# A change to a kernel

A Trainium2 kernel in raw Bass. Each change is traced through the code before it is run; then its result is given, and at the end why.

## The inputs

From the reference program:

~~~python
D_MODEL = 1024
BATCH = 1
SEQ = 512
DEPTH = 1
RWKV_HEAD = 64
D_RWKV = D_MODEL // 2
N_RWKV_HEADS = D_RWKV // RWKV_HEAD
DECAY_LORA = 64
AAA_LORA = 64
GATE_LORA = 160
LN_X_EPS = 64e-5
D_CONV = D_MODEL // 2
CONV_WIDTH = 3
N_MEM = 256
N_XHEADS = 4
XHEAD_DIM = D_MODEL // N_XHEADS
D_FF = 4 * D_MODEL
RMS_EPS = 1e-6
SPLITS = (D_RWKV, D_RWKV, D_RWKV, DECAY_LORA, AAA_LORA, GATE_LORA,
          D_CONV, D_CONV, D_CONV,
          D_MODEL, D_MODEL)
D_IN = sum(SPLITS)
RWKV_COLS = 3 * D_RWKV + DECAY_LORA + AAA_LORA + GATE_LORA
HEAD_DIM = 64
N_Q_HEADS = 8
N_KV_HEADS = 2
GQ = N_Q_HEADS // N_KV_HEADS
WINDOW = 128
BLOCK = 128
ROPE_THETA = 10000.0
D_A = N_Q_HEADS * HEAD_DIM
D_KV = N_KV_HEADS * HEAD_DIM
CHUNK = 128
N_GROUPS = 4
D_B = D_MODEL // 2
GROUP_W = D_B // N_GROUPS
EPS = 1e-6
NEG = -1e30
SPLIT_SIZES = [D_A, D_KV, D_KV, D_A,
               D_B, D_B, D_B,
               2 * D_MODEL]
SPLIT_IDX = [int(s) for s in np.cumsum(SPLIT_SIZES)[:-1]]
def setup_inputs(seed=0):
    out = dict(first_inputs(seed))
    for name, value in second_inputs(seed + 1).items():
        if name != "x":
            out[name + "_2"] = value
    return out
def setup_inputs(seed=0):
    import zlib
    import numpy as np
    out = dict(_drawn_inputs(seed))
    spreads = {}
    factors = {'b_gate': 8.0,
     'w_lora_w': 8.0,
     'a0': 5.54,
     'k_k': 4.368,
     'k_a': 3.78,
     'ln_x_w': 3.972,
     'ln_x_b': 8.0,
     'norm_xattn': 8.0,
     'norm_mem': 7.122,
     'g_post_2': 4.049,
     'sinks_2': 8.0,
     'ln_v_g_2': 7.999,
     'ln_v_b_2': 34.478,
     'b_s_2': 2.737,
     'norm_mlp': 3.776}
    for name, (base, spread) in spreads.items():
        noise = np.random.default_rng([zlib.crc32(name.encode()), seed]).standard_normal(out[name].shape)
        drawn = base * np.exp(spread * noise) if base else spread * noise
        out[name] = __import__('jax').numpy.asarray(drawn.astype(out[name].dtype))
    for name, factor in factors.items():
        out[name] = (out[name] * factor).astype(out[name].dtype)
    return out
~~~

## The kernel

This version passes the check below. Parts that the changes do not touch are left out, as marked.

~~~python
import concourse.bass as bass
from concourse import mybir
from concourse.alu_op_type import AluOpType as ALU
import numpy as np
F32, F32R, I32 = mybir.dt.float32, mybir.dt.float32r, mybir.dt.int32
ACT = mybir.ActivationFunctionType
AX = mybir.AxisListType
S = 512
D = 1024
NP = 128
KT = D // NP
N_MEM = 256
HEADS, HD = 8, 64
HALF = D // 2
FT = HALF // NP
L = 64
NC = S // L
XH, XD = 4, 256
XS = XD ** -0.5
EPS = 1e-6
LNX_EPS = 64e-5
DECAY = float(np.exp(np.float32(-0.5)))
NEG = -1e30
TB = S * 4
N_RW = 15
# ... lines 26 to 29 left out
VECS = [("norm_mix", 8), ("b_gate", 16), ("mu", 15), ("a0", 4), ("k_k", 4), ("k_a", 4), ("r_k", 4),
# ... lines 31 to 33 left out
COL = {}
_n = 0
for _name, _w in VECS:
    COL[_name] = _n
    _n += _w
N_VEC = _n
LEVELS = [1, 2, 4, 8, 16, 32]
MATS = [("ident", 128), ("mean", 128), ("head_sum", 128), ("cumsum", 128), ("chunk_mask", 128),
        ("rotate", 128), ("causal", 128), ("eye", 64)] + [(f"level{s}", 64) for s in LEVELS]
MAT = {}
# ... lines 44 to 47 left out
N_MAT = _n
# ... lines 49 to 66 left out
def window_masks():
    q, j = np.arange(128)[:, None], np.arange(256)[None, :]
    rel = q + 128 - j
    ok = (rel >= 0) & (rel < 128)
    first = ok & (j >= 128)
    return np.concatenate([np.where(first, 0.0, NEG), np.where(ok, 0.0, NEG)], axis=1).astype(np.float32)
SEGMENTS = [("rw", N_RW), ("wkv", 24), ("gate", 4), ("merge", KT), ("mix", KT), ("kv", 2 * KT), ("q", KT), ("xo", KT),
# ... lines 74 to 76 left out
PANELS = [(name, m) for name, count in SEGMENTS for m in range(count)]
FIRST = {name: PANELS.index((name, 0)) for name, _ in SEGMENTS}
N_PANELS = len(PANELS)
TWO = ("merge", "merge2")
W = 3
K_HIGH, K_LOW = 5, 6
ADA_AT = ("down0", "down1")
def ada_part(name, m):
    return KT // 2 * ADA_AT.index(name) + m // 2
OPERAND = {name: 8 * n for n, name in enumerate(
    ("x", "merge", "mix", "q", "xo", "mlp", "hid0", "hid1", "hid2", "hid3", "x4", "merge2", "out2"))}
NEEDS = {"rw": "x", "merge": "merge", "mix": "mix", "q": "q", "xo": "xo", "up0": "mlp", "down0": "hid0",
         "down1": "hid1", "down2": "hid2", "down3": "hid3", "qkv": "x4", "merge2": "merge2", "out2": "out2"}
CLEAR = {"pad": 2, "mix": 3, "xo": 4, "x3": 5, "x3_gained": 6, "kd": 8, "out2": 9}
RW = (12, 13, 14, 0, 4, 8, 1, 5, 9, 2, 6, 10, 3, 7, 11)
RW_ALONE, RW_LORA = 4, 8
F_START, F_NORM, F_AB, F_X, F_SOLVE, F_Z, F_CHAIN, F_TAIL, F_TAIL2 = 4, 6, 4, 4, 1, 2, 1, 3, 5
F_RW = (N_RW - RW_LORA) * KT
F_WKV = (F_RW + 24 * KT) // FT
F_WKV_END = F_WKV - (F_START + F_NORM + F_AB + F_X + 10 * F_SOLVE + 2 * F_Z + 2 * NC * F_CHAIN + 1 + F_TAIL + F_TAIL2)
F2_MAX, F2_SOFTMAX, F2_OUT, F2_LAST = 8, 10, 3, 14
F2_MID = 16 * KT - 2 - 4 * (F2_MAX + F2_SOFTMAX + F2_OUT) - F2_LAST
class Panels:
    def __init__(self, begin, step, end):
        self.begin, self.step, self.end, self.i, self.k = begin, step, end, 0, 0
    def steps(self, count):
        for _ in range(count):
            if self.k == 0:
                self.begin(self.i)
            self.step(self.i, self.k)
            self.k += 1
            if self.k == KT:
                self.leave()
    def multiply(self):
        self.begin(self.i)
        for k in range(KT):
            self.step(self.i, k)
    def leave(self):
        self.end(self.i)
        self.i, self.k = self.i + 1, 0
    def to(self, name):
        assert self.k == 0
        while self.i < (FIRST[name] if name else N_PANELS):
            self.steps(KT)
def build(nc, x_in, mem_in, panels, ada_w, vec_in, mat_in, win_in, lora_in, pos_in, sink_in, ws_in,
          lnv_in, bs_in, out):
    at = [(nc.sbuf_base + 31) // 32 * 32]
    def region(nbytes):
        a = at[0]
        at[0] += (nbytes + 31) // 32 * 32
        assert at[0] <= nc.sbuf_usable_end, f"sbuf {at[0]}"
        return a
    def place(name, shape, offset, dt=F32):
        return nc.alloc_sbuf_tensor_at(name, shape, dt, offset=offset)
    r_x, r_opA, r_opB = region(KT * TB), region(2 * KT * TB), region(2 * KT * TB + 32)
    r_w = region(6 * KT * NP * 4)
    r_p = region(N_IN2 * TB)
    r_rstd, r_pad, r_tmp, r_sq, r_acc = region(TB), region(2 * (S + 8) * 4), region(2 * TB), region(2 * TB), region(TB)
    r_mat, r_vec = region(N_MAT * 4), region(N_VEC * 4)
    r_col = region(64 * 4)
    r_pb, r_st = region(NC * (L + 1) * 4), region(3 * L * 4)
    xT = place("xT", [NP, KT, S], r_x)
    opA = [place(f"opA_{p}", [NP, KT, S], r_opA + n * KT * TB, F32R) for n, p in enumerate(("hi", "lo"))]
    opB = [place(f"opB_{p}", [NP, KT, S], r_opB + n * KT * TB, F32R) for n, p in enumerate(("hi", "lo"))]
    WB = KT * NP * 4
# ... lines 142 to 144 left out
    P = place("P", [NP, N_IN2, S], r_p)
# ... lines 146 to 151 left out
    mats = place("mats", [NP, N_MAT], r_mat)
    vecs = place("vecs", [NP, N_VEC], r_vec)
    cols = place("cols", [NP, 64], r_col)
    adac, gain2, gate2, silc, gain3 = (cols[:, a:b] for a, b in ((0, 24), (24, 32), (32, 40), (40, 48), (48, 56)))
# ... lines 156 to 160 left out
    XSQ = GATE0 + 4
# ... lines 162 to 166 left out
    AR = place("AR", [NP, NC, 2 * L], r_x)
    BKt = place("BK_t", [NP, NC, NP], r_x + 4096)
    GT = place("GT", [NP, NC, 2, 2 * L], r_x + 8192)
    kk, t_b, kp, pinv = (place(f"work{n}", [NP, S], r_x + 8192 + n * TB) for n in range(4))
    BK = place("BK", [NP, NC, 2 * L], r_sg)
    At = place("A_t", [NP, NC, L], r_sg)
    UV = place("UV", [NP, NC, NP], r_sg + 4096)
    X = place("X", [NP, NC, L], r_p + 12 * TB)
    XT = place("XT", [NP, NC, L], r_p + 13 * TB)
    Yt = place("Y", [NP, NC, L], r_p + 14 * TB)
    Z = place("Z", [NP, NC, L], r_p + (GATE0 + 3 * FT - 1) * TB)
    WT = place("WT", [NP, NC, L], r_acc)
    ABT = place("ABT", [NP, NC, L], r_sq)
# ... lines 180 to 184 left out
    HH = [(0, 64), (64, 128)]
# ... lines 186 to 196 left out
    AW = 3 * D
    ada_sum = place("ada_sum", [NP, AW], r_p)
# ... lines 199 to 219 left out
    bank = [nc.alloc_psum_tensor(f"bank{b}", [NP, S], F32) for b in range(8)]
    def mat(name):
        a, w = MAT[name]
        return mats[:, a:a + w]
    def vec(name, m=0):
        c = m + COL[name]
        return vecs[:, c:c + 1]
    def c8(ap):
        return ap.rearrange("p (c l) -> p c l", c=NC)
    def wide(name, n):
        a, w = MAT[name]
        return mats[:, a:a + w].unsqueeze(1).broadcast_to([NP, n, w])
    def tiled(ap):
        return ap.rearrange("(k p) n -> p k n", p=NP)
    def gate_tile(g):
        return GATE0 + g if g < 3 * FT else g - 3 * FT
    sem = nc.alloc_semaphore
# ... lines 237 to 244 left out
    def left_before(i):
        return i // 2
    def left_after(i):
        return i // 2 + 1
# ... lines 249 to 276 left out
    u_mm, u_a, u_v, sp_done, s_mm, st_done, o_mm = (sem("u_multiplied"), sem("u_head0"), sem("u_head1"),
                                                    sem("state_scaled"), sem("state_product"), sem("state_made"),
                                                    sem("output_multiplied"))
    y1_done, ysum_mm, y2_done, y3_done, y6_done, y7_done, y8_done, y9_done = (
        sem("y_out"), sem("y_summed"), sem("y_centred"), sem("y_squared"), sem("y_normed"), sem("y_affine"),
        sem("y_bonus"), sem("y_gated"))
    merge_sum = sem("merge_summed")
    vt_mm, vt_done, score_mm, max_done, negmax, exp_done, rec_done, prob_done = (
        sem("v_mem_turned"), sem("v_mem_copied"), sem("scores_multiplied"), sem("scores_max"), sem("scores_negmax"),
        sem("scores_exp"), sem("exp_reciprocal"), sem("probs_made"))
    turn_mm, pt_a, pt_v, weigh_mm = sem("probs_turned"), sem("probs_t_act"), sem("probs_t_vector"), sem("heads_weighed")
    silu_c, ada_step, ada_mm, ada_cols, hid_done = (sem("silu_c"), sem("ada_step"), sem("ada_multiplied"),
                                                    sem("ada_columns"), sem("hidden_squared"))
    tok_mm, tok_var, tok_root, tok_rec, tok_wide, tok_spread, scaled_done = (
        sem("token_sums"), sem("token_variance"), sem("token_root"), sem("token_reciprocal"), sem("token_wide"),
        sem("token_spread"), sem("x4_scaled"))
    angle_step, trig_done, rot_mm, rope_pool, rope_sin, rope_done = (
        sem("angle_step"), sem("sine"), sem("rotated"), sem("rope_cosine"), sem("rope_sine"), sem("rope_made"))
    silu_half = sem("silu_sigmoid")
    assert N_PANELS == panels.shape[0], (N_PANELS, panels.shape)
    sink_done, bn_step, ws_mm, ws_done, vn_v, vn_g, uz_done, sv_mm, sv_step = (
        sem("sinks_spread"), sem("batch_norm_step"), sem("w_s_turned"), sem("w_s_masked"), sem("v_normed_vector"),
        sem("v_normed_pool"), sem("uz_made"), sem("gating_multiplied"), sem("gating_step"))
    last_add, last_add_v = sem("last_sum_pool"), sem("last_sum_vector")
    swa_copy = sem("v2_copied")
    def tensor_program():
        pe = nc.tensor
        def mm(o, lhsT, rhs, start=True, stop=True):
            return pe.matmul(o, lhsT, rhs, start=start, stop=stop, skip_group_check=True)
        def turn(o, i):
            return pe.transpose(o, i, mat("ident"))
        def begin(i):
            pe.wait_ge(lo_made, i + 1)
            if i >= 2:
                pe.wait_ge(left[i % 2], left_before(i))
        def step(i, k):
            name, m = PANELS[i]
            j = i % 2
            two = name in TWO
            if m == 0 and name in NEEDS:
                pe.wait_ge(op_lo, OPERAND[NEEDS[name]] + k + 1)
            if name == "kv" and m == 0:
                pe.wait_ge(mem_lo, k + 1)
            hi, lo = memo if name == "kv" else opB if name in ("mix", "xo", "merge2") or name[:4] == "down" else opA
            n = N_MEM if name == "kv" else S
            o = bank[2 + j if two and k >= KT // 2 else j][:, 0:n]
            first, end = k % (KT // 2 if two else KT) == 0, (k + 1) % (KT // 2 if two else KT) == 0
            w = i % W
            mm(o, w_hi[w][:, k, :], hi[:, k, 0:n], first, False)
            mm(o, w_hi[w][:, k, :], lo[:, k, 0:n], False, False)
            ins = mm(o, w_lo[w][:, k, :], hi[:, k, 0:n], False, end)
            if k == KT - 1:
                ins.then_inc(multiplied, 1)
        p = Panels(begin, step, lambda i: None)
        def mean(sums, n):
            mm(bank[7][:, 0:n], mat("mean"), sums[:, 0:n]).then_inc(mean_done, 1)
        def token_sums(sums, dst):
            for q in range(S // NP):
                ins = mm(dst[:, q:q + 1], sums[:, q * NP:(q + 1) * NP], mat("mean")[:, 0:1])
            ins.then_inc(tok_mm, 1)
        def token_spread(wide_, ps, n):
            pe.wait_ge(tok_wide, n)
            for q in range(S // NP):
                ins = turn(ps[:, q * NP:(q + 1) * NP], wide_[:, q * NP:(q + 1) * NP])
            ins.then_inc(tok_spread, 1)
        p.multiply()
        pe.wait_ge(sum_v, 4)
        pe.wait_ge(summed, 2)
        mm(bank[7][:, :], mat("mean"), P[:, XSQ, :], True, False)
        mm(bank[7][:, :], mat("mean"), P[:, XSQ + 5, :], False, True).then_inc(mean_done, 1)
        p.leave()
        p.steps((RW_ALONE - 1) * KT)
        def decay(t):
            if t >= 2:
                pe.wait_ge(sg_done, t - 1)
            mm(bank[2 + t % 2][:, :], th[:, t * NP:(t + 1) * NP], lw[:, :]).then_inc(lora_mm, 1)
        def rate(f):
            if f >= 2:
                pe.wait_ge(a_done, f - 1)
            mm(bank[4 + f % 2][:, :], la[64:128, f * NP:(f + 1) * NP], P[64:128, 12, :]).then_inc(lora_mm, 1)
        def out_gate(f):
            if f >= 2:
                pe.wait_ge(g_done, f - 1)
            mm(bank[6 + f % 2][:, :], lg[0][:, f * NP:(f + 1) * NP], P[:, 13, :], True, False)
            mm(bank[6 + f % 2][:, :], lg[1][:, f * NP:(f + 1) * NP], P[0:32, 14, :], False, True).then_inc(lora_mm, 1)
        def decay_sums(f):
            if f >= 2:
                pe.wait_ge(cum_done, f - 1)
            for t in range(FT):
                ins = mm(bank[2 + f % 2][:, t * NP:(t + 1) * NP], sg[:, t, f * NP:(f + 1) * NP], mat("cumsum"))
            ins.then_inc(lora_mm, 1)
# ... lines 368 to 396 left out
        def head_columns(sq_in, sums_ps):
            for q in range(S // NP):
                ins = mm(sums_ps[:, 2 * q:2 * q + 2], sq_in[:, q * NP:(q + 1) * NP], mat("head_sum")[:, 0:NP:HD])
            ins.then_inc(col_mm, 1)
        def head_spread(src, ps, n):
            pe.wait_ge(col_wide, n)
            for q in range(S // NP):
                ins = turn(ps[:, q * NP:(q + 1) * NP], src[:, q * NP:(q + 1) * NP])
            ins.then_inc(col_spread, 1)
        for f in range(FT):
# ... lines 407 to 425 left out
            pe.wait_ge(bo1_done, f + 1)
            mm(bank[2][:, :], mat("head_sum"), t_b[:, :]).then_inc(bo_mm, 1)
            pe.wait_ge(ar2_done, f + 1)
            pe.wait_ge(b3_done, f + 1)
# ... lines 430 to 521 left out
            pe.wait_ge(y1_done, f + 1)
            mm(bank[2][:, :], mat("head_sum"), y[:, :]).then_inc(ysum_mm, 1)
            p.steps(F_TAIL)
            pe.wait_ge(y3_done, f + 1)
# ... lines 526 to 549 left out
        def scores(h):
            for half in range(2):
                if h >= 2:
                    pe.wait_ge(exp_done, 4 * (h - 2) + 2 * half + 2)
                for q in range(2):
                    t = 2 * half + q
                    for d in range(2):
                        ins = mm(bank[2 * (h % 2) + half][:, q * N_MEM:(q + 1) * N_MEM],
                                 qT[:, 2 * h + d, t * NP:(t + 1) * NP], kvT[:, 2 * h + d, :], d == 0, d == 1)
                ins.then_inc(score_mm, 1)
# ... lines 560 to 568 left out
                    ins = turn(bank[4 + mt][:, t * NP:(t + 1) * NP], ex[n][:, t, mt * NP:(mt + 1) * NP])
                ins.then_inc(turn_mm, 1)
            if h + 2 < XH:
                scores(h + 2)
            pe.wait_ge(pt_v, h + 1)
            pe.wait_ge(pt_a, h + 1)
            for d in range(2):
                if h:
                    pe.wait_ge(op_lo, OPERAND["xo"] + 2 * (h - 1) + d + 1)
                for mt in range(2):
                    c = h * XD + d * NP
                    ins = mm(bank[6 + d][:, :], vtm[:, mt, c:c + NP], pT[n][:, mt, :], mt == 0, mt == 1)
                ins.then_inc(weigh_mm, 1)
        p.to("up0")
        p.multiply()
        pe.wait_ge(summed, 2 + 2 * KT)
        mean(acc, S)
        p.leave()
        p.to("down3")
        pe.wait_ge(ada_step, KT)
        for c in range(24):
            ins = mm(bank[6][:, c:c + 1], ada_sum[:, c * NP:(c + 1) * NP], mat("mean")[:, 0:1])
        ins.then_inc(ada_mm, 1)
        p.to("qkv")
        pe.wait_ge(summed, 2 + 3 * KT)
        token_sums(acc, bank[7])
        pe.wait_ge(summed2, KT)
        token_sums(acc2, bank[6])
        token_spread(rstd, bank[5], 1)
        p.multiply()
        token_spread(r1, bank[6], 2)
        p.leave()
        p.to("za")
        def rotate(n, t):
            if n >= 2:
                pe.wait_ge(rope_sin, n - 1)
            mm(bank[6 + n % 2][:, :], mat("rotate"), P[:, t, :]).then_inc(rot_mm, 1)
        p.multiply()
        for i in range(FIRST["ub"] - 2, FIRST["ub"]):
            pe.wait_ge(left[i % 2], left_after(i))
        rotate(0, KD2)
        rotate(1, KD2 + 1)
        rotate(2, 0)
        p.leave()
        p.to("zb")
        p.multiply()
        for t in range(1, 4):
            rotate(2 + t, t)
        pe.wait_ge(rope_sin, 5)
        for n in range(4):
# ... lines 619 to 680 left out
    def scalar_program():
        ac = nc.scalar
        def act(o, i, f, **kw):
            return ac.activation(o, i, f, **kw)
        def load(s, o, i):
            ac.dma_start(o, i).then_inc(s, 16)
# ... lines 687 to 695 left out
        def high(i):
            w = i % W
            ac.wait_ge(raw_here[w], 16 * (i // W + 1))
            act(w_hi[w][:, :, :], w_raw[w][:, :, :], ACT.Copy).then_inc(hi_made, 1)
        def step(i, k):
            if k == K_HIGH and i + 2 < N_PANELS:
                high(i + 2)
        def square_parts(name, m, base, src, j, gain):
            act(opA[0][:, m, :], src, ACT.Copy, scale=gain).then_inc(op_hi, 1)
            if base + m >= 4:
                ac.wait_ge(summed, base + m - 1)
            act(sq[j][:, :], src, ACT.Square).then_inc(squared, 1)
        def gate(i, g):
            j = i % 2
            ac.wait_ge(left[j], left_after(i))
            act(P[:, gate_tile(g), :], tmp[j][:, :], ACT.Sigmoid, bias=vec("b_gate", g)).then_inc(gate_done, 1)
        def end(i):
            name, m = PANELS[i]
            j = i % 2
            if name == "wkv" and m % 6 >= 3:
                gate(i, 3 * (m // 6) + m % 6 - 3)
            elif name == "gate":
                gate(i, 12 + m)
            elif name in ("merge", "merge2"):
                base = 0 if name == "merge" else KT
                ac.wait_ge(merge_sum, base + m + 1)
                act((opB if name == "merge" else opA)[0][:, m, :], tmp[j][:, :], ACT.Copy).then_inc(op_hi, 1)
            elif name in ("mix", "xo"):
                ac.wait_ge(left[j], left_after(i))
                square_parts(name, m, 2 + (0 if name == "mix" else KT), xT[:, m, :], j,
                             vec("norm_xattn" if name == "mix" else "norm_mlp", m))
            elif name[:2] == "up":
                ac.wait_ge(left[j], left_after(i))
                act(opB[0][:, m, :], tmp[j][:, :], ACT.Square).then_inc(op_hi, 1)
            elif name == "down3":
                ac.wait_ge(left[j], left_after(i))
                if m >= 2:
                    ac.wait_ge(summed, 2 + 2 * KT + m - 1)
                act(sq[j][:, :], xT[:, m, :], ACT.Square).then_inc(squared, 1)
                if m >= 2:
                    ac.wait_ge(summed2, m - 1)
                act(tmp[j][:, :], xT[:, m, :], ACT.Square, scale=vec("norm_final", m)).then_inc(squared, 1)
            elif name in ("ub", "vb"):
                ac.wait_ge(multiplied, i + 1)
                act(P[:, (UB if name == "ub" else VB) + m, :], bank[j][:, :], ACT.Gelu).then_inc(left[j], 1)
            elif name in ("za", "zb"):
                ac.wait_ge(multiplied, i + 1)
                if m >= 2 or name == "zb":
                    ac.wait_ge(left[j], left_before(i))
                act(tmp[j][:, :], bank[j][:, :], ACT.Sigmoid).then_inc(silu_half, 1)
            elif name == "gates2":
                ac.wait_ge(multiplied, i + 1)
                if m == 12:
                    ac.wait_ge(weigh_mm, 2 * XH + 4)
                act(P[:, G2 + m, :], bank[j][:, :], ACT.Sigmoid).then_inc(left[j], 1)
            elif name == "out2":
                ac.wait_ge(multiplied, i + 1)
                if m >= 2:
                    ac.wait_ge(summed, 2 + 3 * KT + m - 1)
                act(sq[j][:, :], bank[j][:, :], ACT.Square).then_inc(squared, 1)
        p = Panels(lambda i: None, step, end)
        def root(v, n):
            ac.wait_ge(var_done, n)
            act(v, v, ACT.Sqrt).then_inc(root_done, 1)
        def head_root(n):
            ac.wait_ge(col_var, n)
            act(head_cols, head_cols, ACT.Sqrt).then_inc(col_root, 1)
        high(0)
        for k in range(KT):
            ac.wait_ge(x_here[k // 2], 16)
            act(opA[0][:, k, :], xT[:, k, :], ACT.Copy, scale=vec("norm_mix", k)).then_inc(op_hi, 1)
        high(1)
        p.multiply()
        for k in (0, 5, 1, 2, 6, 3, 7, 4):
            act(P[:, XSQ + k, :], xT[:, k, :], ACT.Square).then_inc(squared, 1)
        root(rstd[:, :], 1)
        p.leave()
# ... lines 773 to 779 left out
        def decay(t):
            ac.wait_ge(lora_mm, t + 1)
            act(sg[:, t, :], bank[2 + t % 2][:, :], ACT.Sigmoid).then_inc(sg_done, 1)
        def rate(f):
            ac.wait_ge(lora_mm, FT + f + 1)
            act(aa[:, f, :], bank[4 + f % 2][:, :], ACT.Sigmoid, bias=vec("a0", f)).then_inc(a_done, 1)
        decay(0)
        decay(1)
# ... lines 788 to 797 left out
        for f in range(FT):
# ... lines 799 to 839 left out
            ac.wait_ge(y6_done, f + 1)
            act(y[:, :], y[:, :], ACT.Identity, scale=vec("ln_x_w", f), bias=vec("ln_x_b", f)).then_inc(y7_done, 1)
            p.steps(F_WKV_END)
        load(x_again, xT[:, :, :], tiled(x_in))
# ... lines 844 to 853 left out
        def memory_parts(ms):
            ac.wait_ge(mem_here, 16)
            for m in ms:
                act(memo[0][:, m, :], memT[:, m, :], ACT.Copy, scale=vec("norm_mem", m)).then_inc(mem_hi, 1)
                if m >= 4:
                    ac.wait_ge(mem_summed, m - 2)
                act(mem_sq[m % 4][:, :], memT[:, m, :], ACT.Square).then_inc(mem_squared, 1)
# ... lines 861 to 882 left out
        def exps(h):
            n, e = h % 2, ex[h % 2]
            nm, su = stat[n][:, 4:8], stat[n][:, 8:12]
            ac.wait_ge(negmax, h + 1)
            if h >= 2:
                ac.wait_ge(turn_mm, 2 * (h - 2) + 2)
            for t in range(4):
                b = 2 * n + t // 2
                act(e[:, t, :], bank[b][:, (t % 2) * N_MEM:(t % 2 + 1) * N_MEM], ACT.Exp, bias=nm[:, t:t + 1],
                    scale=XS, accum_out=su[:, t:t + 1]).then_inc(exp_done, 1)
# ... lines 893 to 904 left out
        p.to("up0")
        act(silc, vecs[:, COL["c"]:COL["c"] + 8], ACT.Sigmoid).then_inc(silu_c, 1)
        p.multiply()
        root(rstd[:, :], 4)
        p.leave()
        p.to("qkv")
        def token_root(v, n):
            ac.wait_ge(tok_var, n)
            act(v, v, ACT.Sqrt).then_inc(tok_root, 1)
        token_root(head_cols, 2)
        for k in range(KT):
            ac.wait_ge(scaled_done, k + 1)
            act(opA[0][:, k, :], tmp[k % 2][:, :], ACT.Identity, bias=adac[:, k:k + 1]).then_inc(op_hi, 1)
        p.to("ub")
        load(pos_here, posi[:, :], pos_in)
        ac.wait_ge(tok_spread, 2)
        load(sink_here, sinkb[:, :], sink_in)
        load(sink_here, wm[:, :], win_in)
        def sine(dst, n):
            ac.wait_ge(angle_step, n)
            act(dst[:, :], dst[:, :], ACT.Sin).then_inc(trig_done, 1)
# ... lines 926 to 973 left out
    def gpsimd_program():
        gp = nc.gpsimd
        def tt(o, a, b, op):
            return gp.tensor_tensor(o, a, b, op)
        def load(s, o, i):
            gp.dma_start(o, i).then_inc(s, 16)
        for q in (1, 3):
            load(x_here[q], xT[:, 2 * q:2 * q + 2, :], tiled(x_in)[:, 2 * q:2 * q + 2, :])
        for j in range(2):
            gp.memset(pad[j][:, 0:1], 0.0).then_inc(cleared, 1)
        def accumulate(to, part, squares, sums, n):
            gp.wait_ge(squares[0], squares[1])
            gp.wait_ge(sums, n - 1)
            tt(to, to, part, ALU.add).then_inc(sums, 1)
        def end(i):
            name, m = PANELS[i]
            j = i % 2
            if name == "rw":
                gp.wait_ge(left[j], left_after(i))
                if m == 0:
                    gp.wait_ge(cleared, CLEAR["pad"])
                tt(tmp[j][:, :], pad[j][:, 0:S], pad[j][:, 1:S + 1], ALU.subtract).then_inc(shifted, 1)
            elif name in ("merge", "merge2"):
                gp.wait_ge(left[j], left_after(i))
                tt(tmp[j][:, :], tmp[j][:, :], sq[j][:, :], ALU.add).then_inc(merge_sum, 1)
            elif name in ("mix", "xo", "out2"):
                n = {"mix": 0, "xo": KT, "out2": 3 * KT}[name] + m
                if m == 0:
                    gp.wait_ge(cleared, CLEAR[name])
                accumulate(acc[:, :], sq[j][:, :], (squared, KT + n + 1 + (KT if name == "out2" else 0)), summed, 3 + n)
            elif name in ADA_AT and m % 2:
                k = ada_part(name, m)
                if k + 2 < KT:
                    gp.wait_ge(ada_step, k + 1)
                    load(ada_rows[k % 2], ada_in[k % 2][:, :], ada_w[(k + 2) * NP:(k + 3) * NP, :])
            elif name == "down3":
                if m == 0:
                    gp.wait_ge(cleared, CLEAR["x3_gained"])
                accumulate(acc[:, :], sq[j][:, :], (squared, 3 * KT + 2 * m + 1), summed, 3 + 2 * KT + m)
                accumulate(acc2[:, :], tmp[j][:, :], (squared, 3 * KT + 2 * m + 2), summed2, 1 + m)
# ... lines 1014 to 1044 left out
        def memory_sums(ms):
            for m in ms:
                accumulate(mem_sum[:, :], mem_sq[m % 4][:, :], (mem_squared, m + 1), mem_summed, m + 2)
# ... lines 1048 to 1075 left out
        def rope(n, dst, t):
            gp.wait_ge(rot_mm, n + 1)
            if n == 0:
                gp.wait_ge(trig_done, 2)
            tt(dst, P[:, t, :], cosT[:, :], ALU.mult).then_inc(rope_pool, 1)
# ... lines 1081 to 1109 left out
        for n, k in enumerate((0, 2, 4)):
            gp.wait_ge(sv_step, 12 + k + 1)
            tt(xT[:, k, :], xT[:, k, :], P[:, k, :], ALU.add).then_inc(last_add, 1)
    def vector_program():
        ve = nc.vector
        def tt(o, a, b, op):
            return ve.tensor_tensor(o, a, b, op)
        def ts(o, a, s1, op0, s2=None, op1=None):
            if op1 is None:
                return ve.tensor_scalar(o, a, s1, None, op0)
            return ve.tensor_scalar(o, a, s1, s2, op0, op1)
        def stt(o, a, s, b, op0, op1):
            return ve.scalar_tensor_tensor(o, a, s, b, op0, op1)
        def low(i):
            w = i % W
            ve.wait_ge(hi_made, i + 1)
            tt(w_lo[w][:, :, :], w_raw[w][:, :, :], w_hi[w][:, :, :].bitcast(F32), ALU.subtract).then_inc(lo_made, 1)
        def modulation(k):
            ve.wait_ge(ada_rows[k % 2], 16 * (k // 2 + 1))
            if k == 0:
                ve.wait_ge(silu_c, 2)
                ts(ada_sum[:, :], ada_in[0][:, :], silc[:, 0:1], ALU.mult).then_inc(ada_step, 1)
            else:
                ve.wait_ge(ada_step, k)
                stt(ada_sum[:, :], ada_in[k % 2][:, :], silc[:, k:k + 1], ada_sum[:, :], ALU.mult,
                    ALU.add).then_inc(ada_step, 1)
        def step(i, k):
            if k == K_LOW and i + 2 < N_PANELS:
                low(i + 2)
            name, m = PANELS[i]
            if k == KT - 1 and name in ADA_AT and m % 2:
                modulation(ada_part(name, m))
        def low_part(op, m, src, n):
            ve.wait_ge(op_hi, n)
            tt(op[1][:, m, :], src, op[0][:, m, :].bitcast(F32), ALU.subtract).then_inc(op_lo, 1)
        def low_gained(op, m, src, gain, n):
            ve.wait_ge(op_hi, n)
            stt(op[1][:, m, :], src, gain, op[0][:, m, :].bitcast(F32), ALU.mult, ALU.subtract).then_inc(op_lo, 1)
        def end(i):
            name, m = PANELS[i]
# ... lines 1150 to 1153 left out
            if name == "rw":
                tt(pad[j][:, 1:S + 1], ps, rstd[:, :], ALU.mult).then_inc(left[j], 1)
                ve.wait_ge(shifted, m + 1)
                stt(P[:, RW[m], :], tmp[j][:, :], vec("mu", RW[m]), pad[j][:, 1:S + 1], ALU.mult, ALU.add).then_inc(rw_done, 1)
            elif name == "wkv":
                f, e = divmod(m, 6)
# ... lines 1160 to 1166 left out
            elif name == "gate":
# ... lines 1168 to 1173 left out
                ve.wait_ge(conv_done, 5 * m + 1)
                ts(cc, u[:, 0:S], vec("conv_w", m), ALU.mult).then_inc(conv_done, 1)
                ve.wait_ge(conv_done, 5 * m + 2)
                stt(cc, u[:, 1:S + 1], vec("conv_w", 4 + m), cc, ALU.mult, ALU.add).then_inc(conv_done, 1)
                ve.wait_ge(conv_done, 5 * m + 3)
                stt(cc, u[:, 2:S + 2], vec("conv_w", 8 + m), cc, ALU.mult, ALU.add).then_inc(conv_done, 1)
                ve.wait_ge(conv_done, 5 * m + 4)
                tt(cb, cb, cc, ALU.mult).then_inc(conv_done, 1)
            elif name in ("merge", "merge2"):
                one = name == "merge"
                a, b = (GATE0 + m, gate_tile(8 + m)) if one else (G2 + m, G2 + 8 + m)
                if one:
                    ve.wait_ge(gate_done, 16)
                elif m == 0:
                    ve.wait_ge(left[(FIRST["merge2"] - 2) % 2], left_after(FIRST["merge2"] - 2))
                    ve.wait_ge(left[(FIRST["merge2"] - 1) % 2], left_after(FIRST["merge2"] - 1))
# ... lines 1190 to 1192 left out
                low_part(opB if one else opA, m, tmp[j][:, :], OPERAND["mix" if one else "out2"] + m + 1)
            elif name in ("mix", "xo"):
                tt(xT[:, m, :], ps, xT[:, m, :], ALU.add).then_inc(left[j], 1)
                ve.wait_ge(left[j], left_after(i))
                low_gained(opA, m, xT[:, m, :], vec("norm_xattn" if name == "mix" else "norm_mlp", m),
                           OPERAND["q" if name == "mix" else "mlp"] + m + 1)
            elif name == "kv":
                tt(kvT[:, m, :], bank[j][:, 0:N_MEM], rstd_m[:, :], ALU.mult).then_inc(left[j], 1)
            elif name == "q":
                tt(qT[:, m, :], ps, rstd[:, :], ALU.mult).then_inc(left[j], 1)
            elif name[:2] == "up":
                stt(tmp[j][:, :], ps, 0.0, rstd[:, :], ALU.max, ALU.mult).then_inc(left[j], 1)
                ve.wait_ge(left[j], left_after(i))
                n = OPERAND["hid" + name[2]] + m + 1
                tt(hid[j][:, :], tmp[j][:, :], tmp[j][:, :], ALU.mult).then_inc(hid_done, 1)
                ve.wait_ge(hid_done, n - OPERAND["hid0"])
                low_part(opB, m, hid[j][:, :], n)
            elif name[:4] == "down":
                tt(xT[:, m, :], ps, xT[:, m, :], ALU.add).then_inc(left[j], 1)
            elif name == "qkv":
                ve.tensor_copy(P[:, m, :], ps).then_inc(left[j], 1)
            elif name in ("za", "zb"):
                ve.wait_ge(silu_half, (0 if name == "za" else 4) + m + 1)
                tt(P[:, (ZA if name == "za" else ZB) + m, :], ps, tmp[j][:, :], ALU.mult).then_inc(left[j], 1)
            elif name == "out2":
                ve.wait_ge(squared, 5 * KT + m + 1)
                ts(P[:, m, :], ps, gate2[:, m:m + 1], ALU.mult).then_inc(left[j], 1)
        p = Panels(lambda i: None, step, end)
        def inv_root(dst, src, n):
            ve.wait_ge(mean_done, n)
            ts(dst, src, 1.0, ALU.mult, EPS, ALU.add).then_inc(var_done, 1)
            ve.wait_ge(root_done, n)
            ve.reciprocal(dst, dst).then_inc(rstd_done, 1)
            ve.wait_ge(rstd_done, n)
        ve.wait_ge(const_in, 32)
        low(0)
        for k in range(KT):
            ve.wait_ge(x_here[k // 2], 16)
            low_gained(opA, k, xT[:, k, :], vec("norm_mix", k), k + 1)
        low(1)
        p.multiply()
# ... lines 1234 to 1242 left out
        def out_gate(f):
            ve.wait_ge(lora_mm, 2 * FT + f + 1)
            ve.tensor_copy(gg[:, f, :], bank[6 + f % 2][:, :]).then_inc(g_done, 1)
        def decay_sums(f):
            ve.wait_ge(lora_mm, 3 * FT + f + 1)
            ve.tensor_copy(cum[:, f, :], bank[2 + f % 2][:, :]).then_inc(cum_done, 1)
# ... lines 1249 to 1260 left out
        def head_inv_root(cols_ps, dst, scale, op, eps, n):
            ve.wait_ge(col_mm, n)
            ts(head_cols, cols_ps[:, 0:2 * S // NP], scale, ALU.mult, eps, op).then_inc(col_var, 1)
            ve.wait_ge(col_root, n)
            ve.reciprocal(head_cols, head_cols).then_inc(col_rec, 1)
            ve.wait_ge(col_rec, n)
            ve.tensor_copy(dst[:, :].rearrange("p (q h) -> p q h", h=HD),
                           head_cols.unsqueeze(2).broadcast_to([NP, 2 * S // NP, HD])).then_inc(col_wide, 1)
        for f in range(FT):
            rt, kt, vt, at_ = P[:, f, :], P[:, f + 4, :], P[:, f + 8, :], aa[:, f, :]
            ve.wait_ge(rw_done, 6 + 3 * f)
            if f:
                ve.wait_ge(o_mm, NC * f)
            ts(kk[:, :], kt, vec("k_k", f), ALU.mult).then_inc(kk_done, 1)
            ve.wait_ge(kk_done, f + 1)
            tt(t_b[:, :], kk[:, :], kk[:, :], ALU.mult).then_inc(kksq_done, 1)
# ... lines 1277 to 1279 left out
            ve.wait_ge(ones, 1)
            stt(AR[:, :, 0:L], c8(kk[:, :]), -1.0, Pb[:, :, 0:L], ALU.mult, ALU.mult).then_inc(ar0_done, 1)
            ve.wait_ge(a_done, f + 1)
            ts(kp[:, :], at_, -1.0, ALU.add, vec("k_a", f), ALU.mult).then_inc(kp1_done, 1)
            p.steps(F_NORM)
            ve.wait_ge(col_spread, 2 * f + 1)
# ... lines 1286 to 1289 left out
            ve.wait_ge(kp1_done, f + 1)
            stt(kp[:, :], kp[:, :], 1.0, kt, ALU.add, ALU.mult).then_inc(kp2_done, 1)
            ve.wait_ge(kp2_done, f + 1)
            ve.wait_ge(pinv_done, f + 1)
            tt(BK[:, :, L:2 * L], c8(kp[:, :]), c8(pinv[:, :]), ALU.mult).then_inc(b3_done, 1)
            stt(t_b[:, :], rt, vec("r_k", f), kp[:, :], ALU.mult, ALU.mult).then_inc(bo1_done, 1)
            p.steps(F_AB)
            ve.wait_ge(ab_mm, 2 * f + 1)
# ... lines 1298 to 1348 left out
            ve.wait_ge(ysum_mm, f + 1)
            stt(y[:, :], bank[2][:, :], -1.0 / HD, y[:, :], ALU.mult, ALU.add).then_inc(y2_done, 1)
            ve.wait_ge(y2_done, f + 1)
            tt(ysq[:, :], y[:, :], y[:, :], ALU.mult).then_inc(y3_done, 1)
# ... lines 1353 to 1365 left out
        def memory_parts(ms):
            for m in ms:
                ve.wait_ge(mem_hi, m + 1)
                stt(memo[1][:, m, :], memT[:, m, :], vec("norm_mem", m), memo[0][:, m, :].bitcast(F32), ALU.mult,
                    ALU.subtract).then_inc(mem_lo, 1)
# ... lines 1371 to 1399 left out
            tt(e[:, :, :], e[:, :, :], rs.unsqueeze(2).broadcast_to([NP, 4, N_MEM]), ALU.mult).then_inc(prob_done, 1)
        softmax(0)
        softmax(1)
        for h in range(XH):
            ve.wait_ge(turn_mm, 2 * h + 1)
            if h >= 2:
                ve.wait_ge(weigh_mm, 2 * (h - 2) + 2)
            ve.tensor_copy(pT[h % 2][:, 0, :], bank[4][:, :]).then_inc(pt_v, 1)
            if h + 2 < XH:
                softmax(h + 2)
            for d in range(2):
                low_part(opB, 2 * h + d, bank[6 + d][:, :], OPERAND["xo"] + 2 * h + d + 1)
        p.to("up0")
        ve.wait_ge(silu_c, 1)
        tt(silc, silc, vecs[:, COL["c"]:COL["c"] + 8], ALU.mult).then_inc(silu_c, 1)
        p.multiply()
        inv_root(rstd[:, :], bank[7][:, :], 4)
        p.leave()
        p.to("down3")
        ve.wait_ge(ada_mm, 1)
        stt(adac, bank[6][:, 0:24], float(D), vecs[:, COL["b_ada"]:COL["b_ada"] + 24], ALU.mult,
            ALU.add).then_inc(ada_cols, 1)
        ve.wait_ge(ada_cols, 1)
        stt(gain2, adac[:, 8:16], 1.0, vecs[:, COL["g_pre"]:COL["g_pre"] + 8], ALU.add, ALU.mult).then_inc(ada_cols, 1)
        ve.wait_ge(ada_cols, 2)
        tt(gain3, gain2, vecs[:, COL["norm_final"]:COL["norm_final"] + 8], ALU.mult).then_inc(ada_cols, 1)
        tt(gate2, adac[:, 16:24], vecs[:, COL["g_post"]:COL["g_post"] + 8], ALU.mult).then_inc(ada_cols, 1)
        p.to("qkv")
        def token_reciprocal(v, n):
            ve.wait_ge(tok_root, n)
            ve.reciprocal(v, v).then_inc(tok_rec, 1)
            ve.wait_ge(tok_rec, n)
        def token_wide(v, wide_):
            ve.tensor_copy(wide_[:, :].rearrange("p (q i) -> p q i", i=NP),
                           v.unsqueeze(2).broadcast_to([NP, S // NP, NP])).then_inc(tok_wide, 1)
        rc, r1c = head_cols[:, 0:4], head_cols[:, 4:8]
        ve.wait_ge(tok_mm, 2)
        ts(r1c, bank[7][:, 0:4], EPS, ALU.add).then_inc(tok_var, 1)
        ve.wait_ge(tok_var, 1)
        stt(rc, r1c, EPS, bank[6][:, 0:4], ALU.mult, ALU.add).then_inc(tok_var, 1)
        token_reciprocal(head_cols, 1)
        token_wide(rc, rstd)
        ve.wait_ge(tok_spread, 1)
        ve.wait_ge(ada_cols, 4)
        def scale(k):
            if k >= 2:
                ve.wait_ge(op_lo, OPERAND["x4"] + k - 1)
            stt(tmp[k % 2][:, :], xT[:, k, :], gain3[:, k:k + 1], bank[5][:, :], ALU.mult,
                ALU.mult).then_inc(scaled_done, 1)
        scale(0)
        scale(1)
        for k in range(KT):
            ve.wait_ge(op_hi, OPERAND["x4"] + k + 1)
            stt(opA[1][:, k, :], tmp[k % 2][:, :], adac[:, k:k + 1], opA[0][:, k, :].bitcast(F32), ALU.add,
                ALU.subtract).then_inc(op_lo, 1)
            if k + 2 < KT:
                scale(k + 2)
        p.multiply()
        token_wide(r1c, r1)
        ve.wait_ge(tok_spread, 2)
        for k in range(KT):
            stt(xT[:, k, :], xT[:, k, :], vec("norm_final", k), bank[6][:, :], ALU.mult, ALU.mult)
        p.leave()
        p.to("ub")
        TURN, MAGIC = 2 * np.pi, 1.5 * 2 ** 23
        T1 = 6.28125
        T2 = 0.0019350051879882812
        T3 = TURN - T1 - T2
        def angle(dst, quarter, n):
            steps = [(nr, ang, 1 / TURN, ALU.mult, quarter, ALU.add), (nr, nr, MAGIC, ALU.add, None, None),
                     (nr, nr, -MAGIC, ALU.add, None, None)]
            for o, i, s1, op0, s2, op1 in steps:
                ve.wait_ge(angle_step, n)
                ts(o[:, :], i[:, :], s1, op0, s2, op1).then_inc(angle_step, 1)
                n += 1
            for t_, src in ((T1, ang), (T2, dst), (T3, dst)):
                ve.wait_ge(angle_step, n)
                stt(dst[:, :], nr[:, :], -t_, src[:, :], ALU.mult, ALU.add).then_inc(angle_step, 1)
                n += 1
            ve.wait_ge(angle_step, n)
            ts(dst[:, :], dst[:, :], quarter * TURN, ALU.add, 3.1415925, ALU.min).then_inc(angle_step, 1)
# ... lines 1481 to 1485 left out
        ve.wait_ge(angle_step, 1)
        ts(ang[:, :], ang[:, :], vec("inv_freq"), ALU.mult).then_inc(angle_step, 1)
        angle(sinT, 0.0, 2)
        p.leave()
# ... lines 1490 to 1494 left out
        def rope(n, dst):
            ve.wait_ge(rot_mm, n + 1)
            ve.wait_ge(trig_done, 2)
            tt(rot[n % 2][:, :], bank[6 + n % 2][:, :], sinT[:, :], ALU.mult).then_inc(rope_sin, 1)
            ve.wait_ge(rope_sin, n + 1)
            ve.wait_ge(rope_pool, n + 1)
            tt(dst, dst, rot[n % 2][:, :], ALU.add).then_inc(rope_done, 1)
# ... lines 1502 to 1584 left out
        token_wide(head_cols[:, 0:4], rstd)
        ve.wait_ge(tok_spread, 3)
        for k in range(KT):
            tt(P[:, k, :], P[:, k, :], bank[6][:, :], ALU.mult).then_inc(sv_step, 1)
            if k not in (0, 2, 4):
                ve.wait_ge(sv_step, 12 + k + 1)
                tt(xT[:, k, :], xT[:, k, :], P[:, k, :], ALU.add).then_inc(last_add_v, 1)
    def sync_program():
        sy = nc.sync
# ... lines 1594 to 1597 left out
        for k in range(KT):
            if k in (0, 2, 4):
                sy.wait_ge(last_add, k // 2 + 1)
            else:
                sy.wait_ge(last_add_v, (0, 1, 0, 2, 0, 3, 4, 5)[k])
            sy.dma_start(out[k * NP:(k + 1) * NP, :], xT[:, k, :]).then_inc(stored, 16)
        sy.wait_ge(stored, 16 * KT)
    tensor_program()
# ... lines 1606 to 1609 left out
def tiles_of(v):
    return np.asarray(v).reshape(-1, NP).T
def panelled(w):
    k, n = w.shape
    return w.reshape(k // NP, NP, n // NP, NP).transpose(2, 1, 0, 3).reshape(n // NP, NP, k)
def layout(i):
# ... lines 1616 to 1630 left out
    q, k, v, za, ub, vb, zb, gl = (w2[:, a:b] for a, b in zip(o[:-1], o[1:]))
# ... lines 1632 to 1640 left out
    parts = {
# ... lines 1642 to 1646 left out
        "inv_freq": np.tile(freq, 4),
    }
    vec = np.concatenate([tiles_of(parts[n]) for n, _ in VECS], axis=1)
# ... lines 1650 to 1658 left out
def kernel(**inputs):
    import concourse.bacc as bacc
    from concourse.bass_utils import run_bass_kernel_spmd
    nc = bacc.Bacc("TRN2", target_bir_lowering=False, num_devices=1)
    arrays = layout({k: np.asarray(v) for k, v in inputs.items()})
    aps = [nc.dram_tensor(k, v.shape, mybir.dt.from_np(v.dtype), kind="ExternalInput").ap() for k, v in arrays.items()]
    out = nc.dram_tensor("out", (D, S), F32, kind="ExternalOutput").ap()
    build(nc, *aps, out)
    r = run_bass_kernel_spmd(nc, [arrays], core_ids=[0])
    got = r.results[0]["out"]
    return np.ascontiguousarray(got.T)[None]
~~~

## The check

Each version is built for the chip and then run in the instruction-level simulator with its race detector on. The run must end, and the outputs must be finite and agree with the reference within bounds. A version can fail by a data race, a semaphore race, a deadlock, NaN or inf, wrong values, a read of memory that it has not written, or a refusal by the build. The simulator fills memory that was never written with NaN and refuses most reads of bytes that still belong to an earlier tile.

## Change 1, to the kernel above

~~~diff
--- before.py
+++ after.py
@@ -584,17 +584,20 @@
         pe.wait_ge(summed, 2 + 2 * KT)
         mean(acc, S)
         p.leave()
-        p.to("down3")
+        p.to("qkv")
+        def ada_columns(part):
+            for c in range(KT * part, KT * (part + 1)):
+                ins = mm(bank[4][:, c:c + 1], ada_sum[:, c * NP:(c + 1) * NP], mat("mean")[:, 0:1])
+            ins.then_inc(ada_mm, 1)
         pe.wait_ge(ada_step, KT)
-        for c in range(24):
-            ins = mm(bank[6][:, c:c + 1], ada_sum[:, c * NP:(c + 1) * NP], mat("mean")[:, 0:1])
-        ins.then_inc(ada_mm, 1)
-        p.to("qkv")
+        ada_columns(1)
         pe.wait_ge(summed, 2 + 3 * KT)
         token_sums(acc, bank[7])
         pe.wait_ge(summed2, KT)
         token_sums(acc2, bank[6])
+        ada_columns(0)
         token_spread(rstd, bank[5], 1)
+        ada_columns(2)
         p.multiply()
         token_spread(r1, bank[6], 2)
         p.leave()
@@ -1415,16 +1418,17 @@
         p.multiply()
         inv_root(rstd[:, :], bank[7][:, :], 4)
         p.leave()
-        p.to("down3")
-        ve.wait_ge(ada_mm, 1)
-        stt(adac, bank[6][:, 0:24], float(D), vecs[:, COL["b_ada"]:COL["b_ada"] + 24], ALU.mult,
-            ALU.add).then_inc(ada_cols, 1)
+        p.to("qkv")
+        def ada_columns(part, n):
+            c = slice(KT * part, KT * (part + 1))
+            ve.wait_ge(ada_mm, n)
+            stt(adac[:, c], bank[4][:, c], float(D), vecs[:, COL["b_ada"] + KT * part:COL["b_ada"] + KT * (part + 1)],
+                ALU.mult, ALU.add).then_inc(ada_cols, 1)
+        ada_columns(1, 1)
         ve.wait_ge(ada_cols, 1)
         stt(gain2, adac[:, 8:16], 1.0, vecs[:, COL["g_pre"]:COL["g_pre"] + 8], ALU.add, ALU.mult).then_inc(ada_cols, 1)
         ve.wait_ge(ada_cols, 2)
         tt(gain3, gain2, vecs[:, COL["norm_final"]:COL["norm_final"] + 8], ALU.mult).then_inc(ada_cols, 1)
-        tt(gate2, adac[:, 16:24], vecs[:, COL["g_post"]:COL["g_post"] + 8], ALU.mult).then_inc(ada_cols, 1)
-        p.to("qkv")
         def token_reciprocal(v, n):
             ve.wait_ge(tok_root, n)
             ve.reciprocal(v, v).then_inc(tok_rec, 1)
@@ -1439,6 +1443,7 @@
         stt(rc, r1c, EPS, bank[6][:, 0:4], ALU.mult, ALU.add).then_inc(tok_var, 1)
         token_reciprocal(head_cols, 1)
         token_wide(rc, rstd)
+        ada_columns(0, 2)
         ve.wait_ge(tok_spread, 1)
         ve.wait_ge(ada_cols, 4)
         def scale(k):
@@ -1454,6 +1459,9 @@
                 ALU.subtract).then_inc(op_lo, 1)
             if k + 2 < KT:
                 scale(k + 2)
+        ada_columns(2, 3)
+        ve.wait_ge(ada_cols, 5)
+        tt(gate2, adac[:, 16:24], vecs[:, COL["g_post"]:COL["g_post"] + 8], ALU.mult).then_inc(ada_cols, 1)
         p.multiply()
         token_wide(r1c, r1)
         ve.wait_ge(tok_spread, 2)
~~~

### Trace

1. The hunks, in order.
 - PE, first part: `p.to("down3")` becomes `p.to("qkv")`. The 24 column matmuls into `bank[6]` become `ada_columns(part)`, 8 each into `bank[4]`, with one `ada_mm` increment per part.
 - PE, second part: the order is part 1, `token_sums` into banks 7 and 6, part 0, `token_spread` into bank 5, part 2, then `p.multiply()`.
 - Vector, first part: one 24-column `stt` becomes `ada_columns(part, n)`, reading `bank[4][:, c]` into `adac[:, c]`. Part 1 comes first; `gate2` moves away.
 - Vector, second part: part 0 is read after `token_wide(rc, rstd)`.
 - Vector, third part: part 2 and `gate2` come after the x4 loop, with a wait on `ada_cols` 5.

2. Counts of `ada_mm`. PE increments once per part in the order 1, 0, 2, giving 1, 2, 3. Vector waits 1 for part 1, 2 for part 0 and 3 for part 2. The numbers match the parts.

3. Counts of `ada_cols`. Part 1 gives 1, `gain2` 2, `gain3` 3, part 0 4, part 2 5, `gate2` 6. `gain2` waits for 1 and reads `adac[:, 8:16]`, which is part 1. `gain3` waits for 2. `ve.wait_ge(ada_cols, 4)` before `scale` covers `gain3` and `adac[:, 0:8]`. Scalar reads `adac[:, k:k + 1]` only after `scaled_done`, incremented by an instruction behind that wait. `gate2` waits for 5 and reads `adac[:, 16:24]`. Its reader is `end` for `out2`, much later on the same engine, behind waits on later vector increments such as `angle_step`. These reads are covered.

4. Could the new order deadlock? PE part 1 needs `ada_step` 8, which vector's `modulation(7)` supplies in `down1`. Vector then waits for `ada_mm` 1, computes gains, waits for `tok_mm` 2 (PE, from its two `token_sums`), and reaches `token_wide`. PE issues part 0 before `token_spread` waits for `tok_wide` 1, so vector's wait for `ada_mm` 2 can be met. Part 2 on PE waits for nothing further; vector's wait for 3 sits after the x4 loop, whose inputs need only `tok_spread` 1. No cycle appears.

5. Is `ada_sum` still intact for the later parts? It spans 3072 floats, 12288 bytes from `r_p`, that is `P[:, 0:6, :]`. `qkv` writes `P[:, 0, :]` only in vector's `p.leave()`, which follows its wait for `ada_mm` 3; panels 1 to 5 come later still. That overlap is ordered. Its life now stretches across `down3`, where `acc2`, `hid` and the like may be written; their placements are in omitted lines, so nothing is concluded about them.

6. Is `bank[4]` free on entry? The printed last use is the softmax turn, copied out with `pt_v`; PE waits `pt_v` 4 before the last weighing. Part 1 comes panels later. The head-transposed uses are finished. Operands are legal: PSUM is written by PE, and vector's `stt` has one PSUM tensor input.

7. Does `start=True` on each column damage other columns? The Trainium skill's PSUM page says that the first-matmul flag clears written bits over the bank, not data, and every column here is a single complete product. Earlier columns keep their data, so values are not harmed by this.

8. Now the sharing of one bank in time. The same page says that two engines must not access one bank and quadrant at once, even at disjoint columns; such a collision raises an error and readers get wrong data. All three parts write 128 partitions of `bank[4]`, and vector reads 128 partitions of it between them. The question is whether PE's next write is ordered after vector's previous read.

9. Part 1 read against part 0 write. Vector: `left` of `down3` m = 7, then `ada_mm` ≥ 1, then the read of `bank[4][:, 8:16]`, signalled by `ada_cols` 1. PE: part 1, then `pe.wait_ge(summed, 2 + 3 * KT)` = 26, `pe.wait_ge(summed2, KT)` = 8, then the write of `bank[4][:, 0:8]`. `summed` 26 comes from gpsimd's accumulation for `down3` m = 7, after scalar's `squared`, after vector's `left`. That `left` precedes the read in vector's program; it does not follow it. PE has no wait on `ada_cols`, and `tok_var` or `tok_wide` are not yet waited for there. Nothing orders the read before the write. In the likely timing the read is done early, because the scalar and gpsimd steps intervene, but that is time, not an order.

10. Part 0 read against part 2 write. PE: `token_spread(rstd, bank[5], 1)` waits for `tok_wide` 1, issues four transposes into bank 5, then writes `bank[4][:, 16:24]`. Vector increments `tok_wide` at `token_wide(rc, rstd)` and only afterwards issues `ada_columns(0, 2)`, reading `bank[4][:, 0:8]`. So once more the increment PE waits for lies before the read. The four transposes and one small vector instruction run side by side with no semaphore between the read and the write. Part 1's own read is closed here, since it precedes `tok_wide`.

11. Did the earlier order have this hole? There vector read `bank[6][:, 0:24]` before any `down3` ending, so `left` of `down3`, then `squared`, then `summed` 26 carried the read to PE's `token_sums` into bank 6. Moving the read behind the last `left` takes that path away. The removed blocks dropped no other wait: `ada_step` KT is still there.

12. Other bank uses nearby. `token_sums(acc2, bank[6])` no longer meets an adaptive read. `token_spread(r1, bank[6], 2)` waits `tok_wide` 2, after vector's read of `bank[6][:, 0:4]`. Bank 5 is read by `scale` after `tok_spread` 1. These are ordered.

13. Weighing. Semaphore counts, dataflow and liveness in the printed lines hold. Two pairs on bank 4, at disjoint columns but on all partitions, have no ordering between a vector read and the following PE write. The first met is part 1's read against part 0's write, then part 0's read against part 2's write. Columns being disjoint does not excuse it under the bank rule; the remaining doubt is whether a check looks at bank level for accesses that in practice fall at different times. The forecast is a PSUM bank conflict reported as a data race.

Verdict before the run: it fails with a data race (chance of passing: 25 in 100).

### Result

The version failed with a data race.

~~~text
PsumBankConflict: PSUM bank conflict (core 0): PE WRITE(bank4) and the earlier DVE READ(bank4) both use PSUM bank 4, partitions 0-31, and nothing orders them: the earlier instruction is DVE instruction #812 and engine PE is only synchronized with DVE instructions through #811.
Prior Instruction I-11247 : DVE TensorScalarPtr wait:S[ada_multiplied]>=1 out=[dt.float32@cols_76_set+8:[[64, 128], [1, 8]]] in=[dt.float32@bank4_set+8:[[512, 128], [1, 8]], 1024, dt.float32@vecs_75_set+131:[[156, 128], [1, 8]]] op0=AluOpType.mult reverse0=False op1=AluOpType.add reverse1=False apply_transpose=False is_tensor_scalar_addr=False is_scalar_tensor_tensor=True is_tensor_tensor_scan=False negate_second_output=False  update:S[ada_columns]++1
Current Instruction I-6526 :  PE Matmult out=[dt.float32@bank4_set:[[512, 128], [1, 1]]] in=[dt.float32@mats_74_set+128:[[1344, 128], [1, 1]], dt.float32@ada_sum_127_set:[[3072, 128], [1, 128]]] start_tensor_calc=True stop_tensor_calc=True tile_size=(128, 128) tile_position=(0, 0) 
~~~

## Trying a fix

Step 9 found this: DVE instruction #812 is part 1's read (`bank4_set+8`, `ada_multiplied` >= 1), the current Matmult is part 0's first column, and PE is synchronized only through #811. Step 10's pair, part 0's read against part 2's write, has the same slip and also needs a wait.

~~~diff
--- before.py
+++ after.py
@@ -596,6 +596,8 @@
         pe.wait_ge(summed2, KT)
         token_sums(acc2, bank[6])
+        pe.wait_ge(ada_cols, 1)
         ada_columns(0)
         token_spread(rstd, bank[5], 1)
+        pe.wait_ge(ada_cols, 4)
         ada_columns(2)
         p.multiply()
~~~

Counts 1 and 4 are the increments of vector's reads of parts 1 and 0, so each read precedes the next write. Vector reaches count 4 needing only `ada_mm` 2 and `tok_mm` 2, both issued by PE earlier, so no cycle forms; count 5 follows `ada_mm` 3, behind PE's wait. The remaining risk is `ada_sum` or column storage overlapping something placed in the left-out lines, since it lives longer now. Chance of passing: 85 in 100.

The patched version passed the check.

The run confirms that both waits hold without a deadlock or another fault that the check finds; it was not on a chip. The patch cures the fault; no run tested either wait alone. PE gives up running on past DVE's reads of parts 1 and 0. The forecast's "needing only `ada_mm` 2 and `tok_mm` 2" is false: DVE also waits for scalar's `tok_root` 1, which needs DVE's own `tok_var` 2. The forecast's doubt about left-out placements was a guess.

## Why change 1 failed

By the Trainium skill's PSUM page, two engines must be kept apart by bank and 32-partition quadrant, so disjoint columns do not help. Before the change DVE read before any `down3` ending, so `left`, `squared` and `summed` carried the read to PE. After the change each of the reads of parts 1 and 0 comes after the last DVE increment that reaches PE before its next write to `bank[4]`.

By the PSUM page a real overlap raises an error and spoils data. Whether this pair would overlap on a chip was not run; the scalar and gpsimd work in between makes it unlikely.

The trace in hindsight. Step 9 decided it and named the reported pair, with `summed` 26 and `summed2` 8 recounted correctly. Step 10's second pair, part 0's read against part 2's write, is not in the message; the patched version orders it with `pe.wait_ge(ada_cols, 4)`.

Step 4 has one false phrase: the x4 loop's "inputs need only `tok_spread` 1". It also waits for `ada_cols` 4, `op_hi` and, from k = 2, `op_lo`; the absence of a cycle still holds, also with PE's two new waits.

The result settles step 13's doubt whether the check looks at bank level. Step 5 left `ada_sum` across `down3` open because its neighbours' placements are omitted; the patched version keeps that longer life, and its run reported no fault there.

To carry over. When one PSUM product is split into parts that share a bank and a 32-partition quadrant, and a consumer's read moves behind the increment that used to carry it, check that the writer of each next part waits for the previous read's own increment or for one that is ordered after that read, also through other engines; disjoint columns do not separate engines.
